# A change to a kernel

A Trainium2 kernel in raw Bass. Each change is traced through the code before it is run; then its result is given, and at the end why.

## The inputs

From the reference program:

~~~python
D_MODEL = 1024
BATCH = 1
SEQ = 128
DEPTH = 1
DEC_BATCH = 1
DEC_SEQ = 256
PAST_LEN = 128
GRID_W = 64
FOURIER_WIDTH = D_MODEL
N_FOURIER_GROUPS = 8
FOURIER_GROUP_DIM = FOURIER_WIDTH // N_FOURIER_GROUPS
N_RET_HEADS = D_MODEL // 256
RET_HEAD_DIM = 128
RET_WIDTH = N_RET_HEADS * RET_HEAD_DIM
CHUNK = 128
IN_WIDTH = FOURIER_WIDTH + 4 * RET_WIDTH + 2 * D_MODEL
N_EXPERTS = 64
N_EXPERT_GROUPS = 8
TOPK_GROUPS = 4
TOP_K = 8
EXPERT_DIM = 256
SHARED_DIM = 256
ROUTED_SCALE = 2.5
ROPE_BASE = 10000.0
EPS = 1e-6
kernel_name = 'hybrid_fnet_retention_moe_diffusion_step'
_drawn_inputs = setup_inputs
def setup_inputs(seed: int = 0) -> dict:
    key = jax.random.key(seed)
    ks = jax.random.split(key, 32)
    f32 = jnp.float32
    n = lambda i, shape, s: jax.random.normal(ks[i], shape, f32) * s
    gam = 1.0 - 2.0 ** (-5.0 - jnp.arange(N_RET_HEADS, dtype=f32))
    decay0 = jnp.log(gam) - jnp.log1p(-gam)
    st_shape = (DEC_BATCH, DEPTH, N_RET_HEADS, RET_HEAD_DIM, RET_HEAD_DIM)
    return {
        'x_prompt': n(0, (BATCH, SEQ, D_MODEL), 1.0),
        'x_sample': n(1, (DEC_BATCH, DEC_SEQ, D_MODEL), 1.0),
        'state_ret_fwd': n(2, st_shape, 0.5),
        'state_ret_bwd': n(3, st_shape, 0.5),
        'c': n(4, (DEC_BATCH, D_MODEL), 1.0),
        'c_ctx': n(5, (D_MODEL,), 1.0),
        'w_ada': n(6, (DEPTH, D_MODEL, 6 * D_MODEL), 0.5 * D_MODEL ** -0.5),
        'b_ada': n(7, (DEPTH, 6 * D_MODEL), 0.02),
        'norm1_g': 1.0 + n(8, (DEPTH, D_MODEL), 0.01),
        'norm2_g': 1.0 + n(9, (DEPTH, D_MODEL), 0.01),
        'w_in': n(10, (DEPTH, D_MODEL, IN_WIDTH), D_MODEL ** -0.5),
        'ret_decay_fwd': decay0[None] + n(11, (DEPTH, N_RET_HEADS), 0.01),
        'ret_decay_bwd': decay0[None] + n(12, (DEPTH, N_RET_HEADS), 0.01),
        'ret_gn_g': 1.0 + n(13, (DEPTH, RET_WIDTH), 0.01),
        'w_four_out': n(14, (DEPTH, FOURIER_WIDTH, D_MODEL), FOURIER_WIDTH ** -0.5),
        'w_ret_out': n(15, (DEPTH, RET_WIDTH, D_MODEL), RET_WIDTH ** -0.5),
        'w_out': n(16, (DEPTH, D_MODEL, D_MODEL), D_MODEL ** -0.5),
        'w_router': n(17, (DEPTH, D_MODEL, N_EXPERTS), D_MODEL ** -0.5),
        'router_bias': n(18, (DEPTH, N_EXPERTS), 0.01),
        'w_exp_gate': n(19, (DEPTH, N_EXPERTS, D_MODEL, EXPERT_DIM), D_MODEL ** -0.5),
        'w_exp_up': n(20, (DEPTH, N_EXPERTS, D_MODEL, EXPERT_DIM), D_MODEL ** -0.5),
        'w_exp_down': n(21, (DEPTH, N_EXPERTS, EXPERT_DIM, D_MODEL), EXPERT_DIM ** -0.5),
        'w_shared_gate': n(22, (DEPTH, D_MODEL, SHARED_DIM), D_MODEL ** -0.5),
        'w_shared_up': n(23, (DEPTH, D_MODEL, SHARED_DIM), D_MODEL ** -0.5),
        'w_shared_down': n(24, (DEPTH, SHARED_DIM, D_MODEL), SHARED_DIM ** -0.5),
        'final_norm_g': 1.0 + n(25, (D_MODEL,), 0.01),
    }
def setup_inputs(seed=0):
    import zlib
    import numpy as np
    out = dict(_drawn_inputs(seed))
    spreads = {}
    factors = {'state_ret_fwd': 5.785,
     'state_ret_bwd': 4.86,
     'norm1_g': 5.297,
     'norm2_g': 3.075,
     'ret_gn_g': 6.639,
     'final_norm_g': 5.604}
    for name, (base, spread) in spreads.items():
        noise = np.random.default_rng([zlib.crc32(name.encode()), seed]).standard_normal(out[name].shape)
        drawn = base * np.exp(spread * noise) if base else spread * noise
        out[name] = __import__('jax').numpy.asarray(drawn.astype(out[name].dtype))
    for name, factor in factors.items():
        out[name] = (out[name] * factor).astype(out[name].dtype)
    return out
~~~

## The kernel

This version passes the check below. Parts that the changes do not touch are left out, as marked.

~~~python
import numpy as np
import concourse.bass as bass
from concourse import mybir
from concourse.alu_op_type import AluOpType as ALU
from contextlib import ExitStack
F32 = mybir.dt.float32
BF16 = mybir.dt.bfloat16
I32 = mybir.dt.int32
ACT = mybir.ActivationFunctionType
AX = mybir.AxisListType
P = 128
D = 1024
KC = D // P
CTX, LAT = 128, 256
T = CTX + LAT
TT = T // P
H = 4
RW = H * P
G = 8
E = 64
EG = 8
TOPG = 4
ED = 256
SLOTS = 64
EPS = 1e-6
ROUTED_SCALE = 2.5
GRID_W = 64
ROPE_BASE = 10000.0
ROWS = 2 * T + P
BIG = 3.0e38
CELL = 2048
PIECE = 2 * CELL
NPIECE_SLOTS = 6
NSLOT = 4
EXPERT = 3 * CELL
FURTHER = 64
BANKS = 8
def constants():
# ... lines 39 to 60 left out
    parts["slot"] = np.tile(a(1, SLOTS + 1)[None], (P, 1))
    nr = T // SLOTS
    parts["tie"] = np.tile((a(EG)[None] < a(EG)[:, None]).astype(float).reshape(1, -1), (P, 1))
    parts["over"] = np.tile((SLOTS * a(1, nr))[None], (P, 1))
# ... lines 65 to 74 left out
def distances():
    delta = np.arange(3 * P)[None] - P - np.arange(P)[:, None]
    return np.concatenate([np.maximum(delta, 0), np.maximum(-delta, 0)], 1).astype(np.float32)
CONST_AT = constants()[1]
NCONST = max(b for _, b in CONST_AT.values())
PIECES = (["ada2", "ada3", "ada0", "ada1"] + [f"win{i}" for i in range(6)]
          + ["win6", "four0", "win7", "four1", "win8", "win9", "ret", "ada4", "ada5", "out0", "out1",
             "ada8", "ada9", "ada6", "ada7", "ada10", "ada11", "sgu", "sd"])
PIECE_AT = {name: n for n, name in enumerate(PIECES)}
def psum_tiles():
    out = []
    def mod(name):
        out.extend((f"{name}{j}", "V") for j in range(2))
        out.extend((f"{name}_row{c}{j}", "V" if name.startswith("sc") else "A") for c in range(2) for j in range(2))
# ... lines 89 to 126 left out
TILES = psum_tiles()
TILE_AT = {name: n for n, (name, _) in enumerate(TILES)}
TURN = {}
for _n, (_name, _eng) in enumerate(TILES):
    TURN[_name] = sum(e == _eng for _, e in TILES[:_n + 1])
LAST_READ = {f"ada{i}": f"{name}{i % 2}" for name, i0 in (("sh1", 0), ("sc1", 2), ("g1", 4), ("sh2", 6), ("sc2", 8), ("g2", 10))
# ... lines 133 to 136 left out
QUAD = 16
def trunk_kernel(nc, A, outs, consts, dists):
    y_prompt, y_sample, new_f, new_b = outs
    ctx = ExitStack()
    with ctx:
        def sb(name, shape, dt=F32):
            return ctx.enter_context(nc.sbuf_tensor(name, shape, dt))
        ring = sb("ring", [P, NSLOT * EXPERT])
        C = sb("consts_sb", [P, NCONST])
        x = sb("x", [P, TT, D])
        hT = sb("hT", [P, KC, T])
        U = sb("U", [P, 3072])
        Fm = sb("Fm", [P, 3072])
        VG = sb("VG", [P, 3072])
        QK = sb("QK", [P, 3072])
        DT = sb("DT", [P, H, 3 * P])
        MB = sb("MB", [P, 1024])
        S0 = sb("S0", [P, 2, H, P])
        AB = sb("AB", [P, 2, 768])
        work = sb("work", [P, 1024])
        small = sb("small", [P, 256])
        cond = sb("cond", [P, 2, KC])
        condr = sb("condr", [P, KC, 32])
        cbf = sb("cbf", [P, 2, P], BF16)
        idx = sb("idx", [P, E + FURTHER], I32)
        cw = sb("cw", [P, E + FURTHER])
        gather_rows = sb("gather_rows", [P, NSLOT], I32)
        scatter_rows = sb("scatter_rows", [P, NSLOT], I32)
        rows_further = sb("rows_further", [P, 1], I32)
        tab = sb("tab", [1, 2 * E + 1], I32)
        ps = [ctx.enter_context(nc.psum_tensor(f"bank{i}", [P, 512], F32)) for i in range(BANKS)]
        h2_rows = nc.dram_tensor("h2_rows", [ROWS, 512], F32, kind="Internal").ap()
        y_rows = [nc.dram_tensor(f"y_rows{n}", [ROWS, 512], F32, kind="Internal").ap() for n in range(3)]
        sems = {}
        def sem(name):
            if name not in sems:
                sems[name] = ctx.enter_context(nc.semaphore(name))
            return sems[name]
        def const(name, rows=P):
            a, b = CONST_AT[name]
            return C[0:rows, a:b]
        ident = const("ident")
# ... lines 179 to 198 left out
        hst = small[:, 136:184].rearrange("p (n c) -> p n c", c=4)
        AB1 = AB[:, :, :].rearrange("p a b -> p (a b)")
        def rows_of(buf, at):
            return buf[:, at:at + 2048].rearrange("p (c n) -> p c n", c=2)
# ... lines 203 to 211 left out
        SECTION = {
# ... lines 213 to 219 left out
        HN = {1: [Fm[:, 2048:3072], VG[:, 2048:3072], U[:, 2048:3072]],
# ... lines 221 to 232 left out
        xg_f = QK[:, 2048:2560]
# ... lines 234 to 236 left out
        yb_f = AB1[:, 1024:1536]
# ... lines 238 to 241 left out
        R = DTf.rearrange("p (n c e) -> p n c e", n=8, c=TT)
# ... lines 243 to 253 left out
        further_n, before_n, end_n, total = [rg[0:E, n:n + 1] for n in (257, 258, 259, 260)]
        total = total[0:1, :]
# ... lines 256 to 268 left out
        def piece(name):
            s = PIECE_AT[name] % NPIECE_SLOTS
            return ring[:, s * PIECE:(s + 1) * PIECE]
        def piece_landed(eng, name, parts=1):
            n = PIECE_AT[name]
            eng.wait_ge(sem(f"piece_slot{n % NPIECE_SLOTS}"), LANDED[name])
# ... lines 275 to 278 left out
        def expert(s):
            w = ring[:, s * EXPERT:(s + 1) * EXPERT]
            return (w[:, 0:CELL].rearrange("p (k f) -> p k f", k=KC),
                    w[:, CELL:2 * CELL].rearrange("p (k f) -> p k f", k=KC),
                    w[:, 2 * CELL:3 * CELL].rearrange("p (j d) -> p j d", j=2))
        def emptied(eng, name):
            eng.wait_ge(sem(f"emptied_{TILES[TILE_AT[name]][1]}"), TURN[name])
        def computed(eng, name):
            eng.wait_ge(sem("tile_done"), TILE_AT[name] + 1)
        for name in ("tile_done", "emptied_A", "emptied_V"):
            sem(name)
        block = ctx.enter_context(nc.Block())
        def stand_alone(eng, signal):
            eng.sem_inc(sem(signal), 1)
        def column(table, b):
            return table[:, b:b + 1] if isinstance(b, int) else table[:, bass.ds(b, 1)]
        def many(eng):
            eng.wait_ge(sem("table_ready"), 1)
            return eng.value_load(tab[0:1, 2 * E:2 * E + 1], min_val=0, max_val=1)
        def further_blocks(eng, e, block):
            n = eng.value_load(column(tab[0:1, :], e), min_val=0, max_val=T // SLOTS - 1)
            with eng.If(n > 0):
                first = eng.value_load(column(tab[0:1, :], e + E), min_val=0, max_val=FURTHER - T // SLOTS)
                with eng.Fori(0, n) as i:
                    block(first + i)
        def load_expert(sp, row, s):
            w = ring[:, s * EXPERT:(s + 1) * EXPERT]
            src = (lambda a: a[row:row + P, :]) if isinstance(row, int) else (lambda a: a[bass.ds(row, P), :])
            sp.dma_start(w[:, 0:CELL], src(w_eg)).then_inc(sem(f"gate_up_slot{s}"), 16)
            sp.dma_start(w[:, CELL:2 * CELL], src(w_eu)).then_inc(sem(f"gate_up_slot{s}"), 16)
            sp.dma_start(w[:, 2 * CELL:3 * CELL], src(w_ed)).then_inc(sem(f"down_slot{s}"), 16)
        @block.sync
        def _(sp):
# ... lines 312 to 345 left out
            for t in range(TT):
                sp.wait_ge(sem("out_ready"), t + 1)
                dst = y_prompt[0, :, :] if t == 0 else y_sample[0, (t - 1) * P:t * P, :]
                sp.dma_start(dst, x[:, t, :]).then_inc(sem("out_written"), 16)
            sp.wait_ge(sem("out_written"), 16 * TT)
        def gather(pool, b, s):
            nc.gpsimd.tensor_copy(gather_rows[:, s:s + 1], column(idx, b)).then_inc(sem("gather_rows_ready"), 1)
            pool.wait_ge(sem("gather_rows_ready"), b + 1)
            stand_alone(pool, "pool_passed")
            pool.indirect_dma_start(xg[s], None, h2_rows, bass.IndirectOffsetOnAxis(gather_rows[:, s:s + 1], 0),
                                    bounds_check=ROWS - 1).then_inc(sem(f"gathered{s}"), 16)
        def scatter_add(pool, b, s):
            nc.gpsimd.tensor_copy(scatter_rows[:, s:s + 1], column(idx, b)).then_inc(sem("scatter_rows_ready"), 1)
            pool.wait_ge(sem("scatter_rows_ready"), b + 1)
            pool.wait_ge(sem("y_ready"), b + 1)
            if not (isinstance(b, int) and b < 2):
                pool.wait_ge(sem(f"scattered{s % 2}"), (b - s % 2) * 8)
            stand_alone(pool, "pool_passed")
            pool.indirect_dma_start(y_rows[s % 2], bass.IndirectOffsetOnAxis(scatter_rows[:, s:s + 1], 0), yb[s], None,
                                    bounds_check=ROWS - 1, compute_op=ALU.add).then_inc(sem(f"scattered{s % 2}"), 16)
        @block.gpsimd
        def _(pool):
            pool.dma_start(C[:, :], consts).then_inc(sem("consts_in"), 16)
            pool.dma_start(cond[:, 0, :], A["c_ctx"].rearrange("(p k) -> p k", p=P)).then_inc(sem("cond_in"), 16)
            pool.dma_start(cond[:, 1, :], A["c"].rearrange("o (p k) -> (o p) k", p=P)).then_inc(sem("cond_in"), 16)
            def bias_rows(name):
                i, _, bias, gain, _ = SECTION[name]
                pool.dma_start(bias, b_ada[0:1, i * 512:i * 512 + D].broadcast_to([2, D])).then_inc(sem(f"{name}_bias_in"), 16)
                if gain is not None:
                    g = A["norm1_g"] if name == "sc1" else A["norm2_g"]
                    pool.dma_start(gain, g[0:1, :].broadcast_to([P, D])).then_inc(sem(f"{name}_bias_in"), 16)
            bias_rows("sc1")
            bias_rows("sh1")
            pool.dma_start(x[:, 0, :], A["x_prompt"][0, :, :]).then_inc(sem("x_in"), 16)
            pool.dma_start(x[:, 1:3, :], A["x_sample"][0, :, :].rearrange("(t p) d -> p t d", p=P)).then_inc(sem("x_in"), 16)
            pool.dma_start(dist, dists).then_inc(sem("dist_in"), 16)
            pool.dma_start(dec[:, 0:4], A["ret_decay_fwd"][0:1, :].broadcast_to([P, H])).then_inc(sem("decay_in"), 16)
            pool.dma_start(dec[:, 4:8], A["ret_decay_bwd"][0:1, :].broadcast_to([P, H])).then_inc(sem("decay_in"), 16)
            pool.dma_start(S0[:, 0, :, :], A["state_ret_fwd"][0, 0].rearrange("h d e -> d h e")).then_inc(sem("state_in"), 16)
            pool.dma_start(S0[:, 1, :, :], A["state_ret_bwd"][0, 0].rearrange("h d e -> d h e")).then_inc(sem("state_in"), 16)
            pool.dma_start(gn_col, A["ret_gn_g"].rearrange("o (h p) -> (o p) h", p=P), allow_slow_non_contiguous=True).then_inc(sem("gn_in"), 16)
            pool.dma_start(bias_row[:, :], A["router_bias"][0:1, :].broadcast_to([P, E])).then_inc(sem("router_in"), 16)
            nc.gpsimd.memset(AB1[:, 0:512], 0.0).then_inc(sem("zeros"), 1)
            pool.wait_ge(sem("zeros"), 1)
            pool.dma_start(h2_rows[2 * T:ROWS, :], AB1[:, 0:512]).then_inc(sem("pads_written"), 16)
            for n in range(3):
                pool.dma_start(y_rows[n].rearrange("(n p) c -> p n c", p=P),
                               AB1[:, 0:512].unsqueeze(1).broadcast_to([P, ROWS // P, 512])).then_inc(sem("pads_written"), 16)
            pool.wait_ge(sem("pads_written"), 64)
            emptied(pool, "state1")
            pool.dma_start(new_f[0, 0].rearrange("h d e -> d h e"), state_sb[:, 0, :, :]).then_inc(sem("states_written"), 16)
            pool.dma_start(new_b[0, 0].rearrange("h d e -> d h e"), state_sb[:, 1, :, :]).then_inc(sem("states_written"), 16)
            pool.wait_ge(sem("states_written"), 32)
            computed(pool, "retT2")
            bias_rows("g1")
            computed(pool, "ro7")
            pool.dma_start(wr, A["w_router"].rearrange("o (p k) e -> (o p) k e", p=P)).then_inc(sem("router_in"), 16)
            bias_rows("sc2")
            bias_rows("sh2")
            computed(pool, "sc2_row11")
            bias_rows("g2")
            for t in range(TT):
                pool.wait_ge(sem("h2_ready"), t + 1)
                pool.dma_start(h2_rows[2 * t * P:2 * (t + 1) * P, :].rearrange("(p j) n -> p (j n)", j=2),
                               HN[2][t]).then_inc(sem("h2_written"), 16)
            for t in range(TT):
                emptied(pool, f"sd{t}1")
                pool.dma_start(y_rows[0][2 * t * P:2 * (t + 1) * P, :].rearrange("(p j) n -> p (j n)", j=2),
                               ysh).then_inc(sem("y_started"), 16)
                pool.wait_ge(sem("y_started"), 16 * (t + 1))
            pool.dma_start(fin_g, A["final_norm_g"].rearrange("(o n) -> o n", o=1).broadcast_to([P, D])).then_inc(sem("fin_in"), 16)
            pool.wait_ge(sem("h2_written"), 16 * TT)
            pool.wait_ge(sem("index_ready"), 5)
            emptied(pool, "sd21")
            for b in range(NSLOT):
                gather(pool, b, b)
            pool.wait_ge(sem("further_index_ready"), 1)
            pool.wait_ge(sem("table_ready"), 1)
            def further(e):
                def block(u):
                    nc.gpsimd.tensor_copy(rows_further[:, :], column(idx, u + E)).then_inc(sem("rows_further_ready"), 1)
                    pool.wait_ge(sem("rows_further_ready"), u + 1)
                    stand_alone(pool, "pool_passed")
                    pool.indirect_dma_start(xg_f, None, h2_rows, bass.IndirectOffsetOnAxis(rows_further[:, :], 0),
                                            bounds_check=ROWS - 1).then_inc(sem("f_gathered"), 16)
                    pool.wait_ge(sem("f_y_ready"), u + 1)
                    stand_alone(pool, "pool_passed")
                    pool.indirect_dma_start(y_rows[2], bass.IndirectOffsetOnAxis(rows_further[:, :], 0), yb_f, None,
                                            bounds_check=ROWS - 1, compute_op=ALU.add).then_inc(sem("f_scattered"), 16)
                    pool.wait_ge(sem("f_scattered"), u * 16 + 16)
                    stand_alone(pool, "pool_passed")
                further_blocks(pool, e, block)
            def step(b, s):
                if not (isinstance(b, int) and b + NSLOT >= E):
                    pool.wait_ge(sem("tokens_used"), b + 1)
                    stand_alone(pool, "pool_passed")
                    gather(pool, b + NSLOT, s)
                if not (isinstance(b, int) and b + 1 >= E):
                    further(b + 1)
                scatter_add(pool, b, s)
            further(0)
            for b in range(NSLOT):
                step(b, b)
            with pool.Fori(1, E // NSLOT - 1) as i:
                for s in range(NSLOT):
                    step(i * NSLOT + s, s)
            for b in range(E - NSLOT, E):
                step(b, b % NSLOT)
            for n in range(2):
                pool.wait_ge(sem(f"scattered{n}"), 8 * E)
            for t in range(TT):
                for n, dst in enumerate((hTf, Fm, VG)):
                    pool.dma_start(dst[:, t * D:(t + 1) * D],
                                   y_rows[n][2 * t * P:2 * (t + 1) * P, :].rearrange("(p j) n -> p (j n)", j=2)).then_inc(sem(f"y_in{t}"), 16)
        @block.tensor
        def _(pe):
            mm = nc.tensor.matmul
            turn = [0]
            def bank(name):
                n = TILE_AT[name]
                assert n == turn[0], (name, TILES[turn[0]])
                turn[0] += 1
                if n >= BANKS:
                    before, eng = TILES[n - BANKS]
                    pe.wait_ge(sem(f"emptied_{eng}"), TURN[before])
                return ps[n % BANKS]
            def done(ins):
                ins.then_inc(sem("tile_done"), 1)
            def section(name):
# ... lines 475 to 484 left out
                for c in range(2):
                    for j in range(2):
                        o = bank(f"{name}_row{c}{j}")
                        done(mm(o[:, :], cols[:, 9 + c:10 + c].broadcast_to([P, P]), row[:, j * 512:(j + 1) * 512], start=True, stop=True))
            pe.wait_ge(sem("consts_in"), 16)
            pe.wait_ge(sem("cond_ready"), 2)
            section("sc1")
            section("sh1")
            def transposed(n):
                for t in range(TT):
                    pe.wait_ge(sem(f"h{n}_ready"), t + 1)
                    for half in range(2):
                        o = bank(f"h{n}T{t}{half}")
                        for k in range(4):
                            kk = half * 4 + k
                            ins = nc.tensor.transpose(o[:, k * P:(k + 1) * P], HN[n][t][:, kk * P:(kk + 1) * P], ident)
                        done(ins)
# ... lines 502 to 504 left out
            def features(tile, w, m, rhs, kc):
                o = bank(tile)
                for k in range(kc):
                    ins = mm(o[:, 0:T], w[:, k, m * P:(m + 1) * P], rhs[:, k, :], start=(k == 0), stop=(k == kc - 1))
                done(ins)
# ... lines 510 to 690 left out
            def index_products(o, q, table, at):
                pe.wait_ge(sem("onehot_ready"), q + 1)
                for e in range(QUAD):
                    c = at + e
                    for t in range(TT):
                        for half in range(2):
                            ins = mm(o[half * SLOTS:(half + 1) * SLOTS, c * 6:c * 6 + 6], onehot[:, q % 2, t, e, :],
                                     table[:, t, c, :], start=(t == 0), stop=(t == TT - 1))
                return ins
# ... lines 700 to 711 left out
            with pe.If(more > 0):
                for q in range(1, FURTHER // QUAD):
                    index_products(o, E // QUAD + q, M6X, q * QUAD).then_inc(sem("more_index"), 1)
                pe.wait_ge(sem("more_index_out"), 1)
            pe.nop()
            def tokens(b, s, turn):
                par = s % 2
                pe.wait_ge(sem(f"gathered{s}"), turn)
                if not (isinstance(b, int) and b < 2):
                    pe.wait_ge(sem("xT_ready"), b - 1)
                for k in range(4):
                    ins = nc.tensor.transpose(ps[4 + par][:, k * P:(k + 1) * P], xg[s][:, k * P:(k + 1) * P], ident)
                ins.then_inc(sem("tokens_used"), 1)
            def gate_up(b, s, uses):
                par = s % 2
                wg, wu, _ = expert(s)
                pe.wait_ge(sem("xT_ready"), b + 1)
                pe.wait_ge(sem(f"gate_up_slot{s}"), uses)
                if not (isinstance(b, int) and b < 2):
                    pe.wait_ge(sem("hid_ready"), b - 1)
                for k in range(KC):
                    lhs = xT[par][:, k % 4, (k // 4) * SLOTS:(k // 4 + 1) * SLOTS]
                    mm(ps[par][0:SLOTS, 0:ED], lhs, wg[:, k, :], start=(k == 0), stop=(k == KC - 1))
                    ins = mm(ps[par][SLOTS:P, 0:ED], lhs, wu[:, k, :], start=(k == 0), stop=(k == KC - 1))
                ins.then_inc(sem("gate_up_done"), 1)
            def hidden_T(b, par):
                pe.wait_ge(sem("hid_ready"), b + 1)
                if not (isinstance(b, int) and b < 2):
                    pe.wait_ge(sem("hidT_ready"), b - 1)
                stand_alone(pe, "pe_passed")
                for j in range(2):
                    ins = nc.tensor.transpose(ps[6 + par][:, j * SLOTS:(j + 1) * SLOTS], hid[par][SLOTS:P, j:ED:2], ident[SLOTS:P, SLOTS:P])
                ins.then_inc(sem("hidT_done"), 1)
            def down(b, s, uses):
                par = s % 2
                _, _, wd = expert(s)
                pe.wait_ge(sem("hidT_ready"), b + 1)
                pe.wait_ge(sem(f"down_slot{s}"), uses)
                if not (isinstance(b, int) and b < 2):
                    pe.wait_ge(sem("y_ready"), b - 1)
                for j in range(2):
                    mm(ps[2 + par][0:SLOTS, :], hidT[par][:, j, :], wd[:, j, 0:512], start=(j == 0), stop=(j == 1))
                    ins = mm(ps[2 + par][SLOTS:P, :], hidT[par][:, j, :], wd[:, j, 512:1024], start=(j == 0), stop=(j == 1))
                ins.then_inc(sem("down_done"), 1)
            def further(e, i, s):
                par = s % 2
                wg, wu, wd = expert(s)
                def block(u):
                    pe.wait_ge(sem("f_gathered"), u * 16 + 16)
                    pe.wait_ge(sem("xT_ready"), e + 1)
                    for k in range(4):
                        ins = nc.tensor.transpose(ps[4 + par][:, k * P:(k + 1) * P], xg_f[:, k * P:(k + 1) * P], ident)
                    ins.then_inc(sem("f_tokens_used"), 1)
                    pe.wait_ge(sem("f_xT_ready"), u + 1)
                    pe.wait_ge(sem(f"gate_up_slot{s}"), i * 32 + 32)
                    pe.wait_ge(sem(f"down_slot{s}"), i * 16 + 16)
                    if not (isinstance(e, int) and e < 2):
                        pe.wait_ge(sem("y_ready"), e - 1)
                    stand_alone(pe, "pe_passed")
                    for k in range(KC):
                        lhs = xT_f[:, k % 4, (k // 4) * SLOTS:(k // 4 + 1) * SLOTS]
                        mm(ps[par][0:SLOTS, 0:ED], lhs, wg[:, k, :], start=(k == 0), stop=(k == KC - 1))
                        ins = mm(ps[par][SLOTS:P, 0:ED], lhs, wu[:, k, :], start=(k == 0), stop=(k == KC - 1))
                    ins.then_inc(sem("f_gate_up_done"), 1)
                    pe.wait_ge(sem("f_hid_ready"), u + 1)
                    stand_alone(pe, "pe_passed")
                    for j in range(2):
                        ins = nc.tensor.transpose(ps[6 + par][:, j * SLOTS:(j + 1) * SLOTS], hid_f[SLOTS:P, j:ED:2], ident[SLOTS:P, SLOTS:P])
                    ins.then_inc(sem("f_hidT_done"), 1)
                    pe.wait_ge(sem("f_hidT_ready"), u + 1)
                    for j in range(2):
                        mm(ps[2 + par][0:SLOTS, :], hidT_f[:, j, :], wd[:, j, 0:512], start=(j == 0), stop=(j == 1))
                        ins = mm(ps[2 + par][SLOTS:P, :], hidT_f[:, j, :], wd[:, j, 512:1024], start=(j == 0), stop=(j == 1))
                    ins.then_inc(sem("f_down_done"), 1)
                further_blocks(pe, e, block)
            def step(b, i, s, more):
                further(b, i, s)
                gate_up(b, s, i * 32 + 32)
                if more:
                    tokens(b + 1, (s + 1) % NSLOT, i * 16 + (32 if s == NSLOT - 1 else 16))
                if not (isinstance(b, int) and b == 0):
                    down(b - 1, (s - 1) % NSLOT, i * 16 + (16 if s else 0))
                hidden_T(b, s % 2)
# ... lines 795 to 804 left out
        def _(act):
            chain = [0]
            turns = [0]
            def link(ins):
                chain[0] += 1
                ins.then_inc(sem("act_chain"), 1)
                act.wait_ge(sem("act_chain"), chain[0])
            def tile(name):
                act.wait_ge(sem("tile_done"), TILE_AT[name] + 1)
                return ps[TILE_AT[name] % BANKS]
            def emptied_by(ins, name):
                assert TURN[name] == turns[0] + 1, name
                turns[0] += 1
                ins.then_inc(sem("emptied_A"), 1)
            def spread(name):
                rows = SECTION[name][4]
                for c in range(2):
                    for j in range(2):
                        n = f"{name}_row{c}{j}"
                        o = tile(n)
                        emptied_by(nc.scalar.copy(rows[:, c, j * 512:(j + 1) * 512], o[:, :]), n)
            act.wait_ge(sem("cond_in"), 32)
            for c in range(2):
                nc.scalar.activation(condr[:, :, c::2], cond[:, c, :].unsqueeze(2).broadcast_to([P, KC, 16]), ACT.Silu).then_inc(sem("cond_ready"), 1)
            act.wait_ge(sem("x_in"), 32)
            for t in range(TT):
# ... lines 831 to 843 left out
            def hT_half(n):
                for t in range(TT):
                    name = f"h{n}T{t}0"
                    o = tile(name)
                    emptied_by(nc.scalar.copy(hT[:, 0:4, t * P:(t + 1) * P], o[:, :].rearrange("p (k t) -> p k t", k=4)), name)
# ... lines 849 to 912 left out
            o = tile("further")
            emptied_by(nc.scalar.copy(further_sb[:, 0:QUAD, :], o[:, 0:QUAD * 6].rearrange("p (e n) -> p e n", n=6)), "further")
            act.wait_ge(sem("index_ready"), 5)
            act.wait_ge(sem("further_index_ready"), 1)
            act.wait_ge(sem("table_ready"), 1)
            def silu(b, par):
                act.wait_ge(sem("gate_up_done"), b + 1)
                if not (isinstance(b, int) and b < 2):
                    act.wait_ge(sem("hid_ready"), b - 1)
                nc.scalar.activation(sg[par][SLOTS:P, :], ps[par][0:SLOTS, 0:ED], ACT.Silu).then_inc(sem("silu_ready"), 1)
            def outputs(b, s):
                act.wait_ge(sem("down_done"), b + 1)
                if not (isinstance(b, int) and b < NSLOT):
                    act.wait_ge(sem(f"scattered{s % 2}"), (b - s % 2) * 8 - 16)
                nc.scalar.activation(yb[s], ps[2 + s % 2][:, :], ACT.Copy, scale=column(cw, b)).then_inc(sem("y_ready"), 1)
            def further(e, par):
                def block(u):
                    act.wait_ge(sem("f_gate_up_done"), u + 1)
                    nc.scalar.activation(sg_f[SLOTS:P, :], ps[par][0:SLOTS, 0:ED], ACT.Silu).then_inc(sem("f_silu_ready"), 1)
                    act.wait_ge(sem("f_down_done"), u + 1)
                    nc.scalar.activation(yb_f, ps[2 + par][:, :], ACT.Copy, scale=column(cw, u + E)).then_inc(sem("f_y_ready"), 1)
                further_blocks(act, e, block)
            def step(b, s):
                further(b, s % 2)
                silu(b, s % 2)
                if not (isinstance(b, int) and b == 0):
                    outputs(b - 1, (s - 1) % NSLOT)
            for b in range(2 * NSLOT):
                step(b, b % NSLOT)
            with act.Fori(2, E // NSLOT) as i:
                for s in range(NSLOT):
                    step(i * NSLOT + s, s)
            outputs(E - 1, (E - 1) % NSLOT)
# ... lines 946 to 951 left out
        def _(dve):
# ... lines 953 to 955 left out
            def link(ins):
                chain[0] += 1
                ins.then_inc(sem("vec_chain"), 1)
                dve.wait_ge(sem("vec_chain"), chain[0])
            def tile(name):
                dve.wait_ge(sem("tile_done"), TILE_AT[name] + 1)
                return ps[TILE_AT[name] % BANKS]
            def emptied_by(ins, name):
                assert TURN[name] == turns[0] + 1, name
                turns[0] += 1
                ins.then_inc(sem("emptied_V"), 1)
            def section(name):
                _, row, bias, gain, rows = SECTION[name]
                for j in range(2):
# ... lines 970 to 973 left out
                    if j == 0:
                        dve.wait_ge(sem(f"{name}_bias_in"), 16 if gain is None else 32)
                    v.tensor_tensor(row[0:2, cut], row[0:2, cut], bias[:, cut], ALU.add).then_inc(sem(f"{name}_row"), 1)
                if gain is not None:
# ... lines 978 to 1004 left out
            for c in range(6):
                d = 0 if c in (0, 1, 4) else H
                ins = v.tensor_scalar(pw[:, c, :], lg[:, d:d + H], cols[:, c:c + 1], None, ALU.mult)
                if c < 5:
                    link(ins)
            ins.then_inc(sem("dec_args"), 1)
            v.tensor_copy(cbf[:, 0, :], const("before")).then_inc(sem("cbf_ready"), 1)
# ... lines 1012 to 1016 left out
            def modulate(n, scale, shift):
                dve.wait_ge(sem("emptied_V"), TURN[f"{scale}_row11"])
                rs, rh = SECTION[scale][4], SECTION[shift][4]
                for t in range(TT):
                    c = 0 if t == 0 else 1
                    link(v.scalar_tensor_tensor(work[:, :], x[:, t, :], rstd[:, t:t + 1], rs[:, c, :], ALU.mult, ALU.mult))
                    v.tensor_tensor(HN[n][t].rearrange("p (k q) -> p k q", k=KC), work[:, :].rearrange("p (q k) -> p k q", k=KC),
                                    rh[:, c, :].rearrange("p (q k) -> p k q", k=KC), ALU.add).then_inc(sem(f"h{n}_ready"), 1)
                    dve.wait_ge(sem(f"h{n}_ready"), t + 1)
            def hT_half(n):
                for t in range(TT):
                    name = f"h{n}T{t}1"
                    o = tile(name)
                    ins = v.tensor_copy(hT[:, 4:8, t * P:(t + 1) * P], o[:, :].rearrange("p (k t) -> p k t", k=4))
                    emptied_by(ins, name)
            section("sc1")
            section("sh1")
            dve.wait_ge(sem("emptied_A"), TURN["sh1_row11"])
            modulate(1, "sc1", "sh1")
            hT_half(1)
            dve.wait_ge(sem("pads_written"), 64)
            for g in range(G):
                a = AB[:, g % 2, :]
                if g >= 2:
                    dve.wait_ge(sem("tile_done"), TILE_AT[f"pos{g - 2}"] + 1)
                o = tile(f"chan{g}a")
                emptied_by(v.tensor_copy(a[:, 0:512], o[:, :]), f"chan{g}a")
                o = tile(f"chan{g}b")
                emptied_by(v.tensor_copy(a[:, 512:768], o[:, 0:256]), f"chan{g}b")
            for name, nat in (("q", q_nat), ("k", k_nat)):
                for t in range(TT):
                    o = tile(f"{name}{t}")
                    if t == 0:
# ... lines 1050 to 1052 left out
                    sin = const("rope_sin")[:, (t - 1) * P:t * P]
                    cosb = cos.unsqueeze(1).broadcast_to([P, H, P])
                    sin4 = sin.rearrange("p (a b f) -> p a b f", a=2, b=2)
                    src = o[:, :].rearrange("p (h a b f) -> p h a b f", h=H, a=2, b=2)
                    dst = work[:, 0:512].rearrange("p (h a b f) -> p h a b f", h=H, a=2, b=2)
                    for s in range(2):
                        link(v.tensor_tensor(dst[:, :, :, s, :], src[:, :, :, 1 - s, :],
                                             sin4[:, :, s, :].unsqueeze(1).broadcast_to([P, H, 2, 32]), ALU.mult))
                    ins = v.tensor_tensor(work[:, 512:1024].rearrange("p (h n) -> p h n", h=H), o[:, :].rearrange("p (h n) -> p h n", h=H), cosb, ALU.mult)
                    emptied_by(ins, f"{name}{t}")
# ... lines 1063 to 1069 left out
            for d in range(2):
                v.tensor_tensor(kw[:, d, :].rearrange("p (h n) -> p h n", h=H), k_nat[:, 0, :].rearrange("p (h n) -> p h n", h=H),
                                pw[:, 4 + d, :].unsqueeze(2).broadcast_to([P, H, P]), ALU.mult).then_inc(sem("kw_ready"), 1)
            dve.wait_ge(sem("kw_ready"), 2)
            o = tile("sc_ctx")
# ... lines 1075 to 1080 left out
            hn = lambda a: a.rearrange("p (h n) -> p h n", h=H)
            spread4 = lambda a: a.unsqueeze(2).broadcast_to([P, H, P])
            for t in range(TT):
                ow, sq = work[:, 0:512], work[:, 512:1024]
# ... lines 1085 to 1190 left out
            link(v.reciprocal(rg[:, 732:735], ws))
            v.scalar_tensor_tensor(r_w, r_w, ROUTED_SCALE, rg[:, 732:735].unsqueeze(2).broadcast_to([P, TT, E]), ALU.mult, ALU.mult).then_inc(sem("w_ready"), 1)
            dve.wait_ge(sem("w_ready"), 1)
            def brings(table, weights, done):
                v.tensor_copy(table[:, :, :, 1], cols[:, 8:9].unsqueeze(1).broadcast_to([P, TT, E]))
                v.memset(table[:, :, :, 2], 1.0)
                for t in range(TT):
                    v.memset(table[:, t, :, 0], float(P * (t - TT)))
                link(v.tensor_copy(table[:, :, :, 3], weights))
                link(v.tensor_tensor(r_x, weights, table[:, :, :, 3], ALU.subtract))
                link(v.tensor_copy(table[:, :, :, 4], r_x))
                link(v.tensor_tensor(r_x, r_x, table[:, :, :, 4], ALU.subtract))
                v.tensor_copy(table[:, :, :, 5], r_x).then_inc(sem(done), 1)
                dve.wait_ge(sem(done), 1)
# ... lines 1205 to 1212 left out
            dve.wait_ge(sem("rank_ready"), 1)
            emptied_by(v.memset(minus_slots, -float(SLOTS)), "rank")
            cnt = rg[0:E, 256:257]
            o = tile("count")
# ... lines 1217 to 1221 left out
            def onehots(q, ranks, at):
                if q >= 2:
                    dve.wait_ge(sem("onehot_used"), q - 1)
                for t in range(TT):
                    ins = v.tensor_tensor(onehot[:, q % 2, t, :, :],
                                          ranks[:, t, at:at + QUAD].unsqueeze(2).broadcast_to([P, QUAD, SLOTS]),
                                          const("slot").unsqueeze(1).broadcast_to([P, QUAD, SLOTS]), ALU.is_equal)
                ins.then_inc(sem("onehot_ready"), 1)
            onehots(0, r_rank, 0)
# ... lines 1231 to 1234 left out
            slots = const("slot", E)
            v.tensor_scalar(since, slots, -1.0, before_n, ALU.add, ALU.is_ge).then_inc(sem("mine_ready"), 1)
            dve.wait_ge(sem("start_ready"), 1)
            dve.wait_ge(sem("mine_ready"), 1)
            v.scalar_tensor_tensor(mine, slots, end_n, since, ALU.is_lt, ALU.mult).then_inc(sem("mine_ready"), 1)
            dve.wait_ge(sem("mine_ready"), 2)
            v.scalar_tensor_tensor(rounds, slots, before_n, mine, ALU.subtract, ALU.mult).then_inc(sem("mine_ready"), 1)
            onehots(1, r_rank, QUAD)
            o = tile("table")
            link(v.tensor_copy(tab[0:1, 0:2 * E], o[0:1, 0:2 * E]))
            emptied_by(v.tensor_tensor(total, o[0:1, E - 1:E], tab[0:1, 2 * E - 1:2 * E], ALU.add), "table")
            dve.wait_ge(sem("emptied_V"), turns[0])
            v.tensor_scalar(tab[0:1, 2 * E:2 * E + 1], total, float(QUAD), None, ALU.is_gt).then_inc(sem("table_ready"), 1)
            o = tile("rank_x")
            emptied_by(v.tensor_copy(rank_x, o[:, 0:TT * FURTHER].rearrange("p (t e) -> p t e", t=TT)), "rank_x")
            o = tile("w_x")
            emptied_by(v.tensor_copy(w_x, o[:, 0:TT * FURTHER].rearrange("p (t e) -> p t e", t=TT)), "w_x")
            for q in range(2, E // QUAD):
                onehots(q, r_rank, q * QUAD)
            dve.wait_ge(sem("emptied_V"), turns[0])
            brings(M6X, w_x, "m6x_ready")
            onehots(E // QUAD, rank_x, 0)
            def rows_and_weights(src, at, n, done):
                a, b = work[:, 512:512 + n], work[:, 640:640 + n]
                v.tensor_tensor(a, src[:, :, 0], src[:, :, 1], ALU.add).then_inc(sem(done), 1)
                v.tensor_scalar(b, src[:, :, 2], cols[:, 7:8], cols[:, 6:7], ALU.mult, ALU.add).then_inc(sem(done), 1)
                dve.wait_ge(sem(done), 2)
                v.scalar_tensor_tensor(idx[:, at:at + n], a, 2.0, b, ALU.mult, ALU.add).then_inc(sem(done), 1)
                dve.wait_ge(sem(done), 3)
                v.tensor_tensor(a, src[:, :, 3], src[:, :, 4], ALU.add).then_inc(sem(done), 1)
                dve.wait_ge(sem(done), 4)
                v.tensor_tensor(cw[:, at:at + n], a, src[:, :, 5], ALU.add).then_inc(sem(done), 1)
                dve.wait_ge(sem(done), 5)
            dve.wait_ge(sem("emptied_A"), TURN["index"])
            rows_and_weights(index_sb, 0, E, "index_ready")
            dve.wait_ge(sem("emptied_A"), TURN["further"])
            rows_and_weights(further_sb[:, 0:QUAD, :], E, QUAD, "further_first_ready")
            more = many(dve)
            with dve.If(more > 0):
                for q in range(1, FURTHER // QUAD):
                    if q > 1:
                        dve.wait_ge(sem("more_index"), q - 1)
                    for t in range(TT):
                        ins = v.tensor_tensor(onehot[:, q % 2, t, :, :],
                                              rank_x[:, t, q * QUAD:(q + 1) * QUAD].unsqueeze(2).broadcast_to([P, QUAD, SLOTS]),
                                              const("slot").unsqueeze(1).broadcast_to([P, QUAD, SLOTS]), ALU.is_equal)
                    ins.then_inc(sem("onehot_ready"), 1)
                dve.wait_ge(sem("more_index"), FURTHER // QUAD - 1)
                v.tensor_copy(further_sb[:, QUAD:, :], ps[TILE_AT["further"] % BANKS][:, QUAD * 6:FURTHER * 6].rearrange("p (e n) -> p e n", n=6)).then_inc(sem("more_index_out"), 1)
                dve.wait_ge(sem("more_index_out"), 1)
                rows_and_weights(further_sb[:, QUAD:, :], E + QUAD, FURTHER - QUAD, "further_rest_ready")
            v.memset(work[:, 0:1], 0.0).then_inc(sem("further_index_ready"), 1)
            def tokens(b, par):
                dve.wait_ge(sem("tokens_used"), b + 1)
                if not (isinstance(b, int) and b < 2):
                    dve.wait_ge(sem("gate_up_done"), b - 1)
                v.tensor_copy(xT[par], ps[4 + par][:, :].rearrange("p (k s) -> p k s", k=4)).then_inc(sem("xT_ready"), 1)
            def hidden(b, par):
                dve.wait_ge(sem("silu_ready"), b + 1)
                if not (isinstance(b, int) and b < 2):
                    dve.wait_ge(sem("hidT_done"), b - 1)
                v.tensor_tensor(hid[par][SLOTS:P, :], sg[par][SLOTS:P, :], ps[par][SLOTS:P, 0:ED], ALU.mult).then_inc(sem("hid_ready"), 1)
            def hidden_T(b, par):
                dve.wait_ge(sem("hidT_done"), b + 1)
                if not (isinstance(b, int) and b < 2):
                    dve.wait_ge(sem("down_done"), b - 1)
                v.tensor_copy(hidT[par], ps[6 + par][:, 0:2 * SLOTS].rearrange("p (j s) -> p j s", j=2)).then_inc(sem("hidT_ready"), 1)
            def further(e, par):
                def block(u):
                    dve.wait_ge(sem("f_tokens_used"), u + 1)
                    v.tensor_copy(xT_f, ps[4 + par][:, :].rearrange("p (k s) -> p k s", k=4)).then_inc(sem("f_xT_ready"), 1)
                    dve.wait_ge(sem("f_silu_ready"), u + 1)
                    v.tensor_tensor(hid_f[SLOTS:P, :], sg_f[SLOTS:P, :], ps[par][SLOTS:P, 0:ED], ALU.mult).then_inc(sem("f_hid_ready"), 1)
                    dve.wait_ge(sem("f_hidT_done"), u + 1)
                    v.tensor_copy(hidT_f, ps[6 + par][:, 0:2 * SLOTS].rearrange("p (j s) -> p j s", j=2)).then_inc(sem("f_hidT_ready"), 1)
                further_blocks(dve, e, block)
            def step(b, s, more):
                further(b, s % 2)
                if more:
                    tokens(b + 1, (s + 1) % 2)
                hidden(b, s % 2)
                hidden_T(b, s % 2)
# ... lines 1317 to 1339 left out
_INS = ["x_prompt", "x_sample", "state_ret_fwd", "state_ret_bwd", "c", "c_ctx", "w_ada", "b_ada", "norm1_g", "norm2_g",
# ... lines 1341 to 1343 left out
_OUTS = [(1, CTX, D), (1, LAT, D), (1, 1, H, P, P), (1, 1, H, P, P)]
def kernel(**inputs):
# ... lines 1346 to 1349 left out
    for name in _INS:
        a = np.ascontiguousarray(inputs[name])
        arrays[f"in_{name}"] = a
        args[name] = nc.dram_tensor(f"in_{name}", a.shape, mybir.dt.from_np(a.dtype), kind="ExternalInput").ap()
    table = constants()[0]
    arrays["in_consts"] = table
    consts = nc.dram_tensor("in_consts", table.shape, F32, kind="ExternalInput").ap()
    arrays["in_dists"] = distances()
    dists = nc.dram_tensor("in_dists", (P, 6 * P), F32, kind="ExternalInput").ap()
    outs = [nc.dram_tensor(f"out_{i}", shape, F32, kind="ExternalOutput").ap() for i, shape in enumerate(_OUTS)]
# ... lines 1360 to 1363 left out
~~~

## The check

Each version is built for the chip and then run in the instruction-level simulator with its race detector on. The run must end, and the outputs must be finite and agree with the reference within bounds. A version can fail by a data race, a semaphore race, a deadlock, NaN or inf, wrong values, a read of memory that it has not written, or a refusal by the build. The simulator fills memory that was never written with NaN and refuses most reads of bytes that still belong to an earlier tile.

## Change 1, to the kernel above

~~~diff
--- before.py
+++ after.py
@@ -162,8 +162,8 @@
         cw = sb("cw", [P, E + FURTHER])
         gather_rows = sb("gather_rows", [P, NSLOT], I32)
         scatter_rows = sb("scatter_rows", [P, NSLOT], I32)
-        rows_further = sb("rows_further", [P, 1], I32)
-        tab = sb("tab", [1, 2 * E + 1], I32)
+        rows_further = sb("rows_further", [P, 2], I32)
+        tab = sb("tab", [1, 2 * E + 2], I32)
         ps = [ctx.enter_context(nc.psum_tensor(f"bank{i}", [P, 512], F32)) for i in range(BANKS)]
         h2_rows = nc.dram_tensor("h2_rows", [ROWS, 512], F32, kind="Internal").ap()
         y_rows = [nc.dram_tensor(f"y_rows{n}", [ROWS, 512], F32, kind="Internal").ap() for n in range(3)]
@@ -421,16 +421,22 @@
                 gather(pool, b, b)
             pool.wait_ge(sem("further_index_ready"), 1)
             pool.wait_ge(sem("table_ready"), 1)
+            def gather_further(u):
+                nc.gpsimd.tensor_copy(rows_further[:, 0:1], column(idx, u + E)).then_inc(sem("f_gather_ready"), 1)
+                pool.wait_ge(sem("f_gather_ready"), u + 1)
+                stand_alone(pool, "pool_passed")
+                pool.indirect_dma_start(xg_f, None, h2_rows, bass.IndirectOffsetOnAxis(rows_further[:, 0:1], 0),
+                                        bounds_check=ROWS - 1).then_inc(sem("f_gathered"), 16)
             def further(e):
                 def block(u):
-                    nc.gpsimd.tensor_copy(rows_further[:, :], column(idx, u + E)).then_inc(sem("rows_further_ready"), 1)
+                    pool.wait_ge(sem("f_tokens_used"), u + 1)
+                    stand_alone(pool, "pool_passed")
+                    gather_further(u + 1)
+                    nc.gpsimd.tensor_copy(rows_further[:, 1:2], column(idx, u + E)).then_inc(sem("rows_further_ready"), 1)
                     pool.wait_ge(sem("rows_further_ready"), u + 1)
-                    stand_alone(pool, "pool_passed")
-                    pool.indirect_dma_start(xg_f, None, h2_rows, bass.IndirectOffsetOnAxis(rows_further[:, :], 0),
-                                            bounds_check=ROWS - 1).then_inc(sem("f_gathered"), 16)
                     pool.wait_ge(sem("f_y_ready"), u + 1)
                     stand_alone(pool, "pool_passed")
-                    pool.indirect_dma_start(y_rows[2], bass.IndirectOffsetOnAxis(rows_further[:, :], 0), yb_f, None,
+                    pool.indirect_dma_start(y_rows[2], bass.IndirectOffsetOnAxis(rows_further[:, 1:2], 0), yb_f, None,
                                             bounds_check=ROWS - 1, compute_op=ALU.add).then_inc(sem("f_scattered"), 16)
                     pool.wait_ge(sem("f_scattered"), u * 16 + 16)
                     stand_alone(pool, "pool_passed")
@@ -443,6 +449,7 @@
                 if not (isinstance(b, int) and b + 1 >= E):
                     further(b + 1)
                 scatter_add(pool, b, s)
+            gather_further(0)
             further(0)
             for b in range(NSLOT):
                 step(b, b)
@@ -453,6 +460,9 @@
                 step(b, b % NSLOT)
             for n in range(2):
                 pool.wait_ge(sem(f"scattered{n}"), 8 * E)
+            total = pool.value_load(tab[0:1, 2 * E + 1:2 * E + 2], min_val=0, max_val=FURTHER - T // SLOTS)
+            pool.wait_ge(sem("f_gathered"), total * 16 + 16)
+            stand_alone(pool, "pool_passed")
             for t in range(TT):
                 for n, dst in enumerate((hTf, Fm, VG)):
                     pool.dma_start(dst[:, t * D:(t + 1) * D],
@@ -1244,7 +1254,8 @@
             link(v.tensor_copy(tab[0:1, 0:2 * E], o[0:1, 0:2 * E]))
             emptied_by(v.tensor_tensor(total, o[0:1, E - 1:E], tab[0:1, 2 * E - 1:2 * E], ALU.add), "table")
             dve.wait_ge(sem("emptied_V"), turns[0])
-            v.tensor_scalar(tab[0:1, 2 * E:2 * E + 1], total, float(QUAD), None, ALU.is_gt).then_inc(sem("table_ready"), 1)
+            link(v.tensor_copy(tab[0:1, 2 * E + 1:2 * E + 2], total))
+            v.tensor_scalar(tab[0:1, 2 * E:2 * E + 1], total, float(QUAD), None, ALU.is_ge).then_inc(sem("table_ready"), 1)
             o = tile("rank_x")
             emptied_by(v.tensor_copy(rank_x, o[:, 0:TT * FURTHER].rearrange("p (t e) -> p t e", t=TT)), "rank_x")
             o = tile("w_x")
~~~

### Trace

1. The diff, hunk by hunk.
 - `rows_further` grows from [P, 1] to [P, 2] and `tab` from 129 to 130 int32 columns.
 - A new Pool helper `gather_further(u)` uses `rows_further` column 0, semaphore `f_gather_ready`, buffer `xg_f` and semaphore `f_gathered`.
 - `further`'s block now waits on `f_tokens_used`, prefetches block u + 1, and uses column 1 for the scatter. The old gather and its `stand_alone` go.
 - `gather_further(0)` is added before `further(0)`.
 - After the `scattered` waits Pool loads `tab[2E+1]` and waits `f_gathered` for `total * 16 + 16`.
 - DVE copies `total` into `tab[2E+1]`, and the flag at `tab[2E]` turns from `is_gt` to `is_ge` QUAD.

2. Allocation. Growth is 4 bytes per partition for each tensor, so no sum is needed. The offsets `rows_further[:, 0:1]` are a one-column slice of a wider int32 tensor, the same form as `gather_rows[:, s:s + 1]` in `gather`. The new tensor_copy instructions on Pool run from `idx` in SBUF to SBUF, which is legal; no PSUM operand appears.

3. Is `tab[2E+1]` written before it is read? On DVE, `emptied_by(v.tensor_tensor(total, ...), "table")` is followed by `dve.wait_ge(sem("emptied_V"), turns[0])`, so `total` has landed. The Trainium skill's VectorE page says that a same-engine read after write is not safe without a semaphore; that wait supplies one. `link(v.tensor_copy(tab[0:1, 2*E+1:2*E+2], total))` then waits for its own increment before the flag instruction raises `table_ready`. Pool has waited for `table_ready` >= 1 before its first gather of further rows. The load near the end is therefore ordered after the write.

4. Is the value right? `total` is expert 63's block count plus its first block index, thus the number of further blocks. With 384 tokens and 8 choices each there are 3072 assignments, and each further block follows a full block of 64, so the total stays below 48, inside `max_val` 58. The name `total` assigned in the Pool function is local to it; the nested Pool functions do not use it, and DVE keeps the outer slice.

5. Counts of the prefetch, first trips. `gather_further(0)`: `f_gather_ready` becomes 1, the wait is for 1, and `f_gathered` climbs to 16. Block u = 0: PE waits `f_gathered` >= 16, transposes `xg_f`, and `f_tokens_used` becomes 1. Pool waits for 1, copies column E + 1, `f_gather_ready` becomes 2 against a wait of 2, and `f_gathered` heads for 32. Block 7: Pool waits `f_tokens_used` >= 8, then gathers block 8, taking `f_gathered` to 144; PE's block 8 waits for 8 * 16 + 16 = 144. Last block, total - 1: `f_gathered` ends at 16 * (total + 1), exactly the final wait. With total = 0 only the priming gather runs, and 16 is awaited.

6. Can two gathers fill one wait together? The Trainium skill's DMA page warns that a shared semaphore can pass early when two DMAs are in flight. Gather u + 1 is issued only after `f_tokens_used` >= u + 1, raised by a transpose behind PE's full wait on gather u. One gather is in flight at a time, so each threshold has one set of increments that can meet it.

7. Is `xg_f` overwritten while PE reads it? `f_tokens_used` hangs on the last of the four transposes of block u. The TensorE page says matmuls complete in program order, so the first three are finished too. The next write to `xg_f` sits behind that wait.

8. Are the index columns reused too soon? Column 0 is rewritten for u + 1 after `f_tokens_used`, which implies gather u has landed and has finished with its offsets. Column 1 is rewritten in the next block after `pool.wait_ge(sem("f_scattered"), u * 16 + 16)`. `rows_further_ready` still rises once per block and its wait for u + 1 sits before the scatter. The GPSIMD page warns that consecutive Pool instructions are not a barrier; both copies have their own waits before the DMA. The dropped `stand_alone` leaves two waits in a row ahead of one, while `scatter_add` has up to three in that place.

9. Does the early Pool wait form a cycle? Block u on PE needs `f_gathered`, already issued one step ahead, and `xT_ready` >= e + 1. The old block waited later for `f_y_ready` of the same u, which itself needs those transposes and no gather u + 1. For expert 1, Pool issues the gather for expert 4 before `further(1)`, as before, and PE reaches `further(1)` without needing scatter 0. No new edge points backward.

10. Which row numbers does the extra gather at u = total read? Total 10: column E + 10, inside the first QUAD columns, always filled by `rows_and_weights(further_sb[:, 0:QUAD, :], E, QUAD, ...)`. Total 16: column E + 16 lies in the rest, filled only inside `dve.If(more > 0)`. The old `is_gt` would give 0 there; `is_ge` gives 1, so the rest is written. Total 47: column E + 47, also written. PE and DVE load the same flag, so both take the branch at 16. All of these writes precede `further_index_ready`, which Pool awaits.

11. Is a surplus row number harmless? An unowned column has `mine` zero, which by the printed product leaves no slot of 1 to 64 to match, so the base row comes from `cols[:, 6:7]`; the constant itself is left out. The gather carries `bounds_check=ROWS - 1`, pad rows of `h2_rows` are written behind `pads_written`, and the fetched tile is never transposed or scattered. Its contents cannot reach an output.

12. Can the column index overrun? `column(idx, u + 1 + E)` has `first` up to 58 and, with n at most 5, i up to 4: 62 + 1 + 64 = 127, the last of 128 columns. A looser bound of i = 5 would reach 128, but `Fori(0, n)` stops before n; actual values end at or below E + 47. How the builder bounds the loop variable is not printed.

13. Does the unconditional priming gather hit live bytes? `xg_f` is `QK[:, 2048:2560]`. The old code could issue the same gather at that point when expert 0 had a further block, behind `h2_written`, `sd21`, `index_ready` and `further_index_ready`. Other aliases of that slice are partly left out (lines 221 to 241), so no conflict is shown. At the end, the final wait orders the surplus gather before the `y_in` DMAs, which write `hTf`, `Fm` and `VG`.

14. Weighing: no printed line yields a fault. The riskiest access is the surplus read of column E + total, closed by `ALU.is_ge` at total 16 and by the always written first QUAD columns below it; the `xg_f` overwrite is closed by the `f_tokens_used` wait. The remaining doubt is a builder bound at column 127 and the unseen aliases. The forecast is a pass.

Verdict before the run: it passes the check (chance of passing: 83 in 100).

### Result

The version failed with a data race.

~~~text
RaceCondition: Single-core race (core 0)
WRITE(AB) without proper synchronization with prior op READ(AB) that updates f_scattered to 32, but this WRITE only waited on f_scattered >= 16. The prior op is SDMA packets on SWDGE queue 0 (qPoolDynamic) engines 0,1,2,3,4,5,6,7,8,9,10,11,12,13,14,15 (#95 on engine 0).
Prior Instruction I-977 :  PL DMACopy out=[dt.float32@y_rows2_set:[[512, 896], [1, 512]]] in=[dt.float32@AB_set+1024:[[1536, 128], [1, 512]], dt.int32@rows_further_set+1:[[2, 128], [1, 1]], R[Pool_val_895_975]] queue=qPoolDynamic mode=Copy oob_is_err=True cce_op=AluOpType.add single_packet=False ant_dge_precooked=False  update:S[f_scattered]+=16
Current Instruction I-5423 : ACT Activation out=[dt.float32@AB_set+1024:[[1536, 128], [1, 512]]] in=[dt.float32@bank3_set:[[512, 128], [1, 512]], 0, dt.float32@cw_set:R[Activation_tmp_5421][[128, 128], [1, 1]], 0] func=ActivationFunctionType.Copy  update:S[f_y_ready]++1
~~~

## Trying a fix

The race is on `AB_set+1024`, which is `yb_f`. The prior READ is the scatter of block 1, whose end raises `f_scattered` to 32. The current WRITE is ACT's Copy into `yb_f` for block 2, ordered only behind 16, the end of scatter 0. ACT never waited on `f_scattered` itself. Before the change, gather u was issued after Pool's wait for scatter u - 1, so `f_gathered` passed that order through PE to ACT. The change's `gather_further(u + 1)` issues gather 2 in block 1, behind scatter 0 only. A repair must order block u's write behind u * 16. Waiting on ACT directly before the Copy, as `outputs` does, keeps the early gather; moving the gather behind the scatter would undo it. The other further buffers keep their order: `f_silu_ready` of block u follows the Copy of block u - 1 on ACT, so `ps[2 + par]` needs no wait.

~~~diff
--- before.py
+++ after.py
@@ -941,4 +941,5 @@
                     nc.scalar.activation(sg_f[SLOTS:P, :], ps[par][0:SLOTS, 0:ED], ACT.Silu).then_inc(sem("f_silu_ready"), 1)
                     act.wait_ge(sem("f_down_done"), u + 1)
+                    act.wait_ge(sem("f_scattered"), u * 16)
                     nc.scalar.activation(yb_f, ps[2 + par][:, :], ACT.Copy, scale=column(cw, u + E)).then_inc(sem("f_y_ready"), 1)
                 further_blocks(act, e, block)
~~~

Block 2 now waits for 32, so scatter 1 has read `yb_f`; block 0 waits for 0. Scatter u - 1 needs only `f_y_ready` >= u, already raised, so no cycle forms. Scatter u follows this block's Copy, so its increments come after the wait. No space is added. What remains is a hidden fault in an alias of `xg_f`, or in `ps[2 + par]`, whose reuse rests on ACT's program order, as main `down` after a further block already does. A pass is likely. Chance of passing: 87 in 100.

The patched version passed the check.

The run confirms that the added ACT wait cures the reported race; the patched version was not run on a chip. The prefetch stays; each Copy is again held for the previous scatter. The forecast's "Scatter u - 1 needs only `f_y_ready` >= u" is incomplete: that block of Pool also waits for `f_tokens_used` >= u, `f_gather_ready` and `rows_further_ready`. None of these needs ACT's next Copy, so no cycle forms.

## Why change 1 failed

The code and the message decide it: a DMA still reading its source must be ordered before the next write there. Before the change, Pool's wait at the block's end, passed on by the next gather, protected `yb_f`. The Trainium skill's DMA page says that only the full completion increment shows that a DMA is done, so a chip can scatter block 2's values in block 1's rows (not run).

The trace in hindsight. No step followed `yb_f`. Step 7 tested the reuse of `xg_f` and step 8 the reuse of both index columns. Step 9 looked at the moved gather only for a cycle, closing with "No new edge points backward"; the edge that was lost was not asked about.

The assumption was that Pool's wait after the scatter still protected everything. Listing who waits on it would have shown otherwise: ACT's `further` block waits on `f_gate_up_done` and `f_down_done`, and neither implies the previous scatter in every block any longer. Step 14's "no printed line yields a fault" is thus false.

The recounted figures in steps 4, 5 and 12 (3072 assignments, 144, column 127) hold. The surplus gather that steps 10 to 13 examined stays in the patched version.

To carry over. When a prefetch is moved ahead of a wait, list every buffer whose reuse that wait ordered, directly or through the prefetch, and check that some other order covers each; here the scatter's source `yb_f` was such a buffer besides the gather's destination.
